# A change to a kernel

A Trainium2 kernel in raw Bass. Each change is traced through the code before it is run; then its result is given, and at the end why.

## The inputs

From the reference program:

~~~python
D_MODEL = 1024
BATCH = 1
SEQ = 1024
DEPTH = 2
D_MIX = D_MODEL
HEAD_DIM = 64
D_M = D_MIX // 4
M_HEADS = D_M // HEAD_DIM
M_CHUNK = 64
D_A = D_MIX // 4
A_HEADS = D_A // HEAD_DIM
IDX_HEADS = 4
IDX_DIM = 64
TOPK_MAX = 256
Q_BLOCK = 128
D_S = D_MIX // 2
S_HEADS = D_S // HEAD_DIM
S_GROUPS = 2
S_STATE = 128
S_CONV = 4
S_CHUNK = 64
CONV_DIM = D_S + 2 * S_GROUPS * S_STATE
ROPE_THETA = 500000.0
ROPE_DIM = HEAD_DIM // 4
D_FF = -(-8 * D_MODEL // (3 * 256)) * 256
EPS = 1e-6
N_IN = (4 * D_M + 2 * M_HEADS) + (3 * D_A + IDX_HEADS * IDX_DIM + IDX_DIM + IDX_HEADS) + (D_S + CONV_DIM + S_HEADS)
kernel_name = "hymba_style_mlstm_dsa_ssd_hybrid"
_drawn_inputs = setup_inputs
def setup_inputs(seed: int = 0) -> dict:
    key = jax.random.key(seed)
    ks = jax.random.split(key, 18)
    f32 = jnp.float32
    nrm = lambda k, shape, s: jax.random.normal(k, shape, f32) * s
    x = jax.random.normal(ks[0], (BATCH, SEQ, D_MODEL), f32)
    positions = jnp.broadcast_to(jnp.arange(SEQ, dtype=jnp.int32), (BATCH, SEQ))
    norm_w = 1.0 + nrm(ks[1], (DEPTH, 4, D_MODEL), 0.02)
    w_in = nrm(ks[2], (DEPTH, D_MODEL, N_IN), D_MODEL ** -0.5)
    i_bias = nrm(ks[3], (DEPTH, M_HEADS), 0.1)
    f_bias = jax.random.uniform(ks[4], (DEPTH, M_HEADS), f32, 3.0, 6.0)
    mlstm_gate_bias = jnp.concatenate([i_bias, f_bias], axis=-1)
    mlstm_norm_w = 1.0 + nrm(ks[5], (DEPTH, D_M), 0.02)
    conv_w = nrm(ks[6], (DEPTH, S_CONV, CONV_DIM), S_CONV ** -0.5)
    conv_b = nrm(ks[7], (DEPTH, CONV_DIM), 0.02)
    dt0 = jnp.exp(jax.random.uniform(ks[8], (DEPTH, S_HEADS), f32, math.log(1e-3), math.log(1e-1)))
    dt_bias = dt0 + jnp.log(-jnp.expm1(-dt0))
    a_log = jnp.log(jax.random.uniform(ks[9], (DEPTH, S_HEADS), f32, 1.0, 16.0))
    d_skip = 1.0 + nrm(ks[10], (DEPTH, S_HEADS), 0.1)
    ssd_norm_w = 1.0 + nrm(ks[11], (DEPTH, D_S), 0.02)
    w_out = nrm(ks[12], (DEPTH, D_MIX, D_MODEL), D_MIX ** -0.5)
    w_gate = nrm(ks[13], (DEPTH, D_MODEL, D_FF), D_MODEL ** -0.5)
    w_up = nrm(ks[14], (DEPTH, D_MODEL, D_FF), D_MODEL ** -0.5)
    w_down = nrm(ks[15], (DEPTH, D_FF, D_MODEL), D_FF ** -0.5)
    return {"x": x, "positions": positions, "norm_w": norm_w, "w_in": w_in,
            "mlstm_gate_bias": mlstm_gate_bias, "mlstm_norm_w": mlstm_norm_w,
            "conv_w": conv_w, "conv_b": conv_b, "dt_bias": dt_bias, "a_log": a_log,
            "d_skip": d_skip, "ssd_norm_w": ssd_norm_w, "w_out": w_out,
            "w_gate": w_gate, "w_up": w_up, "w_down": w_down}
def setup_inputs(seed=0):
    import zlib
    import numpy as np
    out = dict(_drawn_inputs(seed))
    spreads = {}
    factors = {}
    for name, (base, spread) in spreads.items():
        noise = np.random.default_rng([zlib.crc32(name.encode()), seed]).standard_normal(out[name].shape)
        drawn = base * np.exp(spread * noise) if base else spread * noise
        out[name] = __import__('jax').numpy.asarray(drawn.astype(out[name].dtype))
    for name, factor in factors.items():
        out[name] = (out[name] * factor).astype(out[name].dtype)
    return out
~~~

## The kernel

This version passes the check below. Parts that the changes do not touch are left out, as marked.

~~~python
from contextlib import ExitStack
import numpy as np
import concourse.bass as bass
from concourse import mybir
F32 = mybir.dt.float32
F32R = mybir.dt.float32r
F16 = mybir.dt.float16
U8 = mybir.dt.uint8
I32 = mybir.dt.int32
ACT = mybir.ActivationFunctionType
ALU = mybir.AluOpType
AX = mybir.AxisListType
P = 128
D = 1024
S = 1024
DEPTH = 2
KT = D // P
NT = S // P
PLACES = 3
assert (NT - 2) % PLACES == 0
HALF = 512
HD = 64
MH = 4
AH = 4
SH = 8
SG = 2
DFF = 2816
FB = DFF // 256
# ... lines 29 to 35 stand in the diff
C_AQ, C_AK, C_AV = 1032, 1288, 1544
C_IQ, C_IK, C_IW = 1800, 2056, 2120
# ... lines 38 to 40 left out
U_XBC, U_SZ, U_MO, U_MQ, U_MK, U_MV = 10, 18, 22, 24, 26, 28
N_PROJ = 30
UNIT_COL = {}
for _u0, _c0, _n in ((U_IQ, C_IQ, 2), (U_AK, C_AK, 2), (U_AV, C_AV, 2), (U_AQ, C_AQ, 2), (U_XBC, C_XBC, 8),
                     (U_SZ, C_SZ, 4), (U_MQ, C_MQ, 2), (U_MK, C_MK, 2), (U_MV, C_MV, 2), (U_MO, C_MO, 2)):
# ... lines 46 to 56 left out
        self.sem, self.per_layer = sem, per_layer
# ... lines 58 to 81 left out
def build(nc, x, positions, norm_w, w_in, gate_b, m_norm_w, conv_w, conv_b, dt_bias, a_log, d_skip, s_norm_w,
# ... lines 83 to 87 left out
    with ctx:
        def sb(name, shape, dt=F32, stack=ctx):
            return stack.enter_context(nc.sbuf_tensor(name, shape, dt))
# ... lines 91 to 95 left out
        ps = ctx.enter_context(nc.psum_tensor("ps", [P, 8, HALF], F32))
# ... lines 97 to 111 left out
        width = [(c + 1) * P for c in range(NT)]
# ... lines 113 to 115 left out
        gcol = mb("gcol", [P, NT, 4, MH])
        scol = mb("scol", [P, NT, 4, SH])
        iwc = mb("iwc", [P, NT, AH])
        decm = mb("decm", [P, 2, NT])
        decs = mb("decs", [P, SH, NT])
# ... lines 121 to 125 left out
        ak = ab("ak", [P, 2, S])
        aq = ab("aq", [P, 2, S])
# ... lines 128 to 135 left out
        tap = [ab(f"tap{k}", [P, S]) for k in range(4)]
        kth = ab("kth", [P, NT - 2])
# ... lines 138 to 197 left out
        pj = sig("pj", 4 * FB)
        half_pj = sig("half_pj", 2 * N_PROJ)
# ... lines 200 to 207 stand in the diff
        aux_free = [sig(f"aux_free{s}", (n_aux + 1 - s) // 2) for s in range(2)]
        bias_step = sig("bias_step", 1)
# ... lines 210 to 213 left out
        rope_p = sig("rope_p", 3 * 4)
        acc = sig("acc", NT * AH)
        masked = sig("masked", NT)
        selected = sig("selected", NT - 2)
        taps = sig("taps", 4 * 8)
        conv = sig("conv", 3 * 8)
# ... lines 220 to 238 left out
        with nc.Block() as block:
            @block.sync
            def _(sp):
                sp.dma_start(cst[:, :], table).then_inc(const_in.sem, 16)
                sp.dma_start(smr[:, :].bitcast(I32), positions.broadcast_to([P, S])).then_inc(const_in.sem, 16)
# ... lines 244 to 251 left out
            def _(v):
                ang, turns, half = tap[0], tap[1], tap[2]
                v.wait_ge(const_in.sem, 32)
                v.tensor_copy(ang[:, :], smr[:, :].bitcast(I32)).then_inc(rot_step.sem, 1)
# ... lines 256 to 258 left out
                v.tensor_scalar(turns[:, :], ang[:, :], float(1 / (2 * np.pi)), 12582912.0, ALU.mult, ALU.add).then_inc(rot_step.sem, 1)
                v.wait_ge(rot_step.sem, 3)
                v.tensor_scalar(turns[:, :], turns[:, :], 12582912.0, None, ALU.subtract).then_inc(rot_step.sem, 1)
                for i, part in enumerate(TWO_PI_PARTS):
                    v.wait_ge(rot_step.sem, 4 + i)
                    v.scalar_tensor_tensor(out=ang[:, :], in0=turns[:, :], scalar=-part, in1=ang[:, :],
                                           op0=ALU.mult, op1=ALU.add).then_inc(rot_step.sem, 1)
# ... lines 266 to 268 left out
                v.tensor_scalar(cosf[:, :], half[:, :], -2.0, 1.0, ALU.mult, ALU.add).then_inc(rot_step.sem, 1)
            @block.scalar
            def _(act):
                act.wait_ge(rot_step.sem, 8)
                act.activation(sinf[:, :], tap[0][:, :], ACT.Sin).then_inc(rot_act.sem, 1)
                act.activation(tap[2][:, :], tap[0][:, :], ACT.Sin, scale=0.5).then_inc(rot_act.sem, 1)
                act.wait_ge(rot_act.sem, 2)
                act.activation(tap[2][:, :], tap[2][:, :], ACT.Square).then_inc(rot_act.sem, 1)
        for L in range(DEPTH):
# ... lines 278 to 284 left out
            lg, pt, oatt = [iq[:, 0], iq[:, 1]], [ik[:, :], smw[:, :, :].rearrange("p k n -> p (k n)")], [cosf[:, 0:AH * HD], cosf[:, AH * HD:2 * AH * HD]]
            mx, nb, sm_, rs = 32, 36, 40, 48
            N_PAIRS = NT * AH
            cols_full = sig("cols_full", 3)
            cols_out = sig("cols_out", 3)
            pair01 = ps[:, 0:2, :].rearrange("p a b -> p (a b)")
            pair23 = ps[:, 2:4, :].rearrange("p a b -> p (a b)")
            c_clear = sig("c_clear", 4)
            c_qk = sig("c_qk", N_PAIRS)
            c_max = sig("c_max", N_PAIRS)
            c_bias = sig("c_bias", N_PAIRS)
            c_exp = sig("c_exp", N_PAIRS)
            c_turn = sig("c_turn", N_PAIRS)
            c_pt = sig("c_pt", N_PAIRS)
            c_pv = sig("c_pv", N_PAIRS)
            c_out = sig("c_out", 2 * NT)
            c_cat = sig("c_cat", NT)
# ... lines 302 to 307 stand in the diff
                def _(sp):
                    def x_tile(t):
                        if t >= 2:
                            sp.wait_ge(*aux_full[aux(("norm", t - 2))[0]](L, aux(("norm", t - 2))[1] + 1))
                        sp.dma_start(tap[t % 2][:, :], out[t * P:(t + 1) * P, :]).then_inc(xa_in[t % 2].sem, 16)
                    def unit(u):
                        if u >= 3:
                            sp.wait_ge(*w_lo(L, u - 1))
                        dst = tiles(raw[u % 2][:, :])
                        if u == U_IK:
                            for j in range(2):
                                sp.dma_start(dst[:, :, HD * j:HD * (j + 1)], row(L, w_in_v)[0, :, :, C_IK:C_IK + HD])\
                                  .then_inc(raw_in[u % 2].sem, 16)
                        else:
                            c0 = UNIT_COL[u]
                            sp.dma_start(dst, row(L, w_in_v)[0, :, :, c0:c0 + P]).then_inc(raw_in[u % 2].sem, 16)
# ... lines 324 to 349 left out
                def _(pool):
# ... lines 351 to 359 left out
                    def rotate(i):
                        u, dst = rope_tiles[i]
                        n = 3 * (i - 3)
                        pool.wait_ge(*evicted(u))
                        pool.tensor_tensor(dst, stage[u % 2][:, 3:], cosf[:, :], ALU.mult).then_inc(rope_p.sem, 1)
                        pool.wait_ge(*copied(("rope", i)))
                        pool.tensor_tensor(tap[3][:, :], tap[3][:, :], sinf[:, :], ALU.mult).then_inc(rope_p.sem, 1)
# ... lines 367 to 374 stand in the diff
                    lo(0)
                    lo(1)
                    for u in range(N_PROJ):
                        if u + 2 < N_PROJ:
# ... lines 379 to 383 left out
                    for c in range(KEPT):
# ... lines 385 to 388 left out
                def _(act):
                    def hi(u):
# ... lines 391 to 398 left out
                        act.activation(whi[u % 2][:, :], src, ACT.Copy).then_inc(w_hi.sem, 1)
                    def stat(t):
# ... lines 401 to 404 left out
                        act.activation(tap[2][:, :], tap[t % 2][:, :], ACT.Square, accum_out=small[:, s:s + 1]).then_inc(a_stat.sem, 1)
# ... lines 406 to 409 left out
                    def norm_hi(t):
                        s, n, bank = aux(("norm", t))
                        act.wait_ge(*aux_full[s](L, n + 1))
                        act.activation(act_hi[:, :, t * P:(t + 1) * P], tiles(bank), ACT.Copy).then_inc(a_hi.sem, 1)
                    def evac(u, half):
                        cols = slice(half * HALF, (half + 1) * HALF)
                        if u == U_SM:
                            act.wait_ge(*par_in(L, 16 * 13))
                            act.wait_ge(*projected(u, half))
                            act.activation(smr[:, cols], ps[:, half, :], ACT.Identity, bias=bcol[:, 0:1]).then_inc(half_ev.sem, 1)
                            return
                        v = u - 2
                        if half == 0:
                            if v in rope_of:
                                i = rope_of[v]
                                act.wait_ge(*(rope_v(L, 3 * i + 3) if i < 3 else rope_p(L, 3 * (i - 3) + 3)))
# ... lines 426 to 441 left out
                    def rope_copy(i):
                        s, n, bank = aux(("rope", i))
                        act.wait_ge(*aux_full[s](L, n + 1))
                        if i >= 1:
                            act.wait_ge(*(rope_v(L, 3 * i) if i <= 3 else rope_p(L, 3 * (i - 3))))
                        act.activation(tap[3][:, :], bank, ACT.Copy).then_inc(aux_free[s].sem, 1)
                    def columns(name, dst, src):
                        s, n, bank = aux(name)
                        act.wait_ge(*aux_full[s](L, n + 1))
                        act.activation(dst, src(bank), ACT.Copy).then_inc(aux_free[s].sem, 1)
# ... lines 452 to 454 left out
                    def conv_silu(u):
                        act.wait_ge(*conv(L, 3 * (u - U_XBC) + 3))
                        act.activation(stage[u % 2][:, 3:], tap[0][:, :], ACT.Silu).then_inc(csilu.sem, 1)
                        act.wait_ge(*csilu(L, u - U_XBC + 1))
                        spill_unit(u)
                    def conv_taps(u):
                        act.wait_ge(*evicted(u))
                        if u == U_XBC:
                            act.wait_ge(*copied("cw"))
                            act.wait_ge(*rope_p(L, 12))
                            act.wait_ge(*acc(L, NT * AH))
                        for k in range(4):
                            act.activation(tap[k][:, :], stage[u % 2][:, k:k + S], ACT.Identity,
                                           bias=convc[:, u - U_XBC, 4:5] if k == 3 else 0.0,
                                           scale=convc[:, u - U_XBC, k:k + 1]).then_inc(taps.sem, 1)
# ... lines 470 to 480 left out
                    def whole(u):
                        evac(u, 0)
                        evac(u, 1)
                        if u + 2 < N_PROJ:
                            hi(u + 2)
                    def relu(m):
                        s, n, bank = aux(("idx", m))
                        w = width[m // AH]
                        act.wait_ge(*aux_full[s](L, n + 1))
                        if m >= 2:
# ... lines 491 to 497 stand in the diff
                            rope_copy(rope_of[v])
                        if v in (U_AV, U_AV + 1):
                            columns(("av", v - U_AV), avr[:, :, P * (v - U_AV):P * (v - U_AV + 1)], tiles)
                    def exps(m):
                        c, h = divmod(m, AH)
# ... lines 503 to 505 left out
                        act.activation(lg[m % 2][:, 0:width[c]], lg[m % 2][:, 0:width[c]], ACT.Exp,
                                       bias=small[:, nb + m % 2:nb + m % 2 + 1], scale=HD ** -0.5,
                                       accum_out=small[:, sm_ + AH * (c % 2) + h:sm_ + AH * (c % 2) + h + 1]).then_inc(c_exp.sem, 1)
                    def turned_out(m):
# ... lines 510 to 512 left out
                        act.activation(pt[m % 2][:, 0:width[m // AH]],
                                       ps[:, 4:6, :].rearrange("p a b -> p (a b)")[:, 0:width[m // AH]],
                                       ACT.Copy).then_inc(c_pt.sem, 1)
                    def hi_rows(c):
                        act.wait_ge(*c_cat(L, c + 1))
                        dst = kept(c) if c < KEPT else act_hi[:, 2:4, c * P:(c + 1) * P]
                        act.activation(dst, tiles(ps[:, 6 + c % 2, 256:512]), ACT.Copy).then_inc(c_hi.sem, 1)
                    def kept_hi(c):
# ... lines 521 to 526 stand in the diff
                            turned_out(k - 2)
                        if k < N_PAIRS:
# ... lines 529 to 536 stand in the diff
                        if k == 11:
                            act.wait_ge(*rows_v(L, 2))
                            act.activation(t2, t1, ACT.Ln).then_inc(rows_a.sem, 1)
                        if k == 15:
                            act.wait_ge(*rows_v(L, 16))
                            act.activation(t1[32:36], t1[32:36], ACT.Exp).then_inc(rows_a.sem, 1)
                            act.activation(t1[64:68], t1[64:68], ACT.Exp).then_inc(rows_a.sem, 1)
                            act.activation(t1[96:100], t1[96:100], ACT.Exp, scale=-1.0).then_inc(rows_a.sem, 1)
                            act.activation(dec_row, dec_row, ACT.Exp).then_inc(rows_a.sem, 1)
                        if k == 17:
                            act.wait_ge(*rows_v(L, 22))
# ... lines 548 to 566 stand in the diff
                    whole(2)
                    rope_copy(0)
                    whole(3)
                    rope_copy(1)
                    evac(4, 0)
# ... lines 572 to 578 stand in the diff
                        relus(q + 1)
                        relus(q + 2)
                        evac(u, 1)
# ... lines 582 to 588 stand in the diff
                            conv_silu(u - 1)
                        if U_XBC <= u < U_XBC + 8:
                            conv_taps(u)
                        if u >= U_SZ:
# ... lines 593 to 599 stand in the diff
                        attend(k + 2)
                        evac(u, 1)
                        if u + 2 < N_PROJ:
                            hi(u + 2)
# ... lines 604 to 611 stand in the diff
                        act.sem_inc(act_fin.sem, 1)
                @block.tensor
                def _(pe):
                    def quarter(u, q):
                        half, s = q // 2, u % 2
                        if q == 0:
                            pe.wait_ge(*w_lo(L, u + 1))
                        if q % 2 == 0 and u >= 1:
                            pe.wait_ge(*evicted(u - 1, half))
                        wh, wl = tiles(whi[s][:, :]), tiles(wlo[s][:, :])
                        cols = slice(half * HALF, (half + 1) * HALF)
                        for k in range(4 * (q % 2), 4 * (q % 2) + 4):
                            for m, (w, a) in enumerate(((wh, act_hi), (wh, act_lo), (wl, act_hi))):
                                mm = pe.matmul(ps[:, half, :], w[:, k], a[:, k, cols],
                                               start=(k == 0 and m == 0), stop=(k == KT - 1 and m == 2))
                        if q % 2 == 1:
                            mm.then_inc(half_pj.sem, 1)
# ... lines 629 to 667 left out
                    def index(m):
                        c, h = divmod(m, AH)
                        s, bank = take(("idx", m))
                        q0 = HD * (h % 2)
                        for b0 in range(0, width[c], HALF):
                            b1 = min(b0 + HALF, width[c])
                            mm = pe.matmul(bank[:, b0:b1], iq[q0:q0 + HD, h // 2, c * P:(c + 1) * P],
# ... lines 675 to 681 stand in the diff
                            swap_halves(rope_of[v])
                        if v in (U_AV, U_AV + 1):
                            pe.wait_ge(*evicted(v))
                            turn(("av", v - U_AV), stage[v % 2][:, 3:])
                    def logits(m):
                        c, h = divmod(m, AH)
                        q = slice(HD * (h % 2), HD * (h % 2) + HD)
# ... lines 689 to 699 stand in the diff
                        c = m // AH
                        pe.wait_ge(*c_exp(L, m + 1))
                        if m >= 1:
                            pe.wait_ge(*c_pt(L, m))
                        for j in range(c + 1):
                            mm = pe.transpose(ps[:, 4 + j // 4, (j % 4) * P:(j % 4 + 1) * P], lg[m % 2][:, j * P:(j + 1) * P], ident)
                        mm.then_inc(c_turn.sem, 1)
                    def values(m):
                        c, h = divmod(m, AH)
# ... lines 709 to 711 left out
                        if h == 0 and c >= 2 + KEPT:
                            pe.wait_ge(*c_lo(L, c - 1 - KEPT))
# ... lines 714 to 717 left out
                    def cat_turn(c):
                        pe.wait_ge(*c_out(L, 2 * c + 2))
                        for i in range(2):
                            mm = pe.transpose(ps[:, 6 + c % 2, 256 + i * P:256 + (i + 1) * P], oatt[c % 2][:, i * P:(i + 1) * P], ident)
                        mm.then_inc(c_cat.sem, 1)
                    def row_columns(src):
                        for j in range(NT):
                            mm = pe.transpose(tiles(pair01)[:, j], src[:, j * P:(j + 1) * P], ident)
                        mm.then_inc(cols_full.sem, 1)
                    def attend(k):
                        if k >= 3:
                            values(k - 3)
                        if 2 <= k < N_PAIRS + 2:
                            turn_weights(k - 2)
                        if k < N_PAIRS:
# ... lines 733 to 747 stand in the diff
                                          start=True, stop=True)
                            for h in range(SH):
                                mm = pe.matmul(pair01[:, 16 + 8 * h:24 + 8 * h], cst[0:SH, K_SEL + P * h:K_SEL + P * (h + 1)], al_row,
                                               start=True, stop=True)
                            mm.then_inc(cols_full.sem, 1)
                    quarter(4, 0)
                    quarter(4, 1)
                    swap_halves(2)
# ... lines 756 to 774 stand in the diff
                def _(v):
                    v.wait_ge(*par_in(L, 16 * 13))
                    def normalise(t):
                        v.wait_ge(*a_stat(L, 3 * t + 3))
                        v.scalar_tensor_tensor(out=tap[t % 2][:, :], in0=tap[t % 2][:, :],
# ... lines 780 to 792 left out
                    for i in range(3):
                        u, dst = rope_tiles[i]
                        v.wait_ge(*evicted(u))
                        v.tensor_tensor(dst, stage[u % 2][:, 3:], cosf[:, :], ALU.mult).then_inc(rope_v.sem, 1)
                        v.wait_ge(*copied(("rope", i)))
                        v.tensor_tensor(tap[3][:, :], tap[3][:, :], sinf[:, :], ALU.mult).then_inc(rope_v.sem, 1)
                        v.wait_ge(*rope_v(L, 3 * i + 2))
                        v.tensor_tensor(dst, dst, tap[3][:, :], ALU.add).then_inc(rope_v.sem, 1)
                    v.wait_ge(*copied("iw"))
                    for m in range(NT * AH):
                        c, h = divmod(m, AH)
                        sc = score[:, sbase[c]:sbase[c] + width[c]]
                        v.wait_ge(*copied(("idx", m)))
# ... lines 806 to 808 left out
                        else:
                            v.wait_ge(*acc(L, m))
                            v.scalar_tensor_tensor(out=sc, in0=src, scalar=iwc[:, c, h:h + 1], in1=sc,
                                                   op0=ALU.mult, op1=ALU.add).then_inc(acc.sem, 1)
                    for c in range(NT):
                        diag = score[:, sbase[c] + c * P:sbase[c] + width[c]]
                        v.wait_ge(*acc(L, (c + 1) * AH))
                        v.tensor_tensor(diag, diag, cst[:, K_NEG:K_NEG + P], ALU.add).then_inc(masked.sem, 1)
                    v.wait_ge(*masked(L, NT))
                    for c in range(2):
                        n = score[:, sbase[c]:sbase[c] + width[c]]
# ... lines 820 to 823 left out
                    def maximum(m):
                        c, h = divmod(m, AH)
                        if h == 0 and c >= 2:
                            v.wait_ge(*selected(L, c - 1))
                        v.wait_ge(*c_qk(L, m + 1))
# ... lines 829 to 835 stand in the diff
                        v.tensor_scalar(small[:, nb + m % 2:nb + m % 2 + 1], small[:, mx + m % 2:mx + m % 2 + 1],
                                        -(HD ** -0.5), None, ALU.mult).then_inc(c_bias.sem, 1)
                    def rows_out(c):
                        v.wait_ge(*c_pv(L, AH * (c + 1)))
                        if c >= 2:
                            v.wait_ge(*c_cat(L, c - 1))
                        v.reciprocal(small[:, rs:rs + AH], small[:, sm_ + AH * (c % 2):sm_ + AH * (c % 2) + AH]).then_inc(c_out.sem, 1)
                        v.wait_ge(*c_out(L, 2 * c + 1))
                        v.tensor_tensor(heads(oatt[c % 2], HD), heads(ps[:, 6 + c % 2, 0:256], HD),
                                        small[:, rs:rs + AH].rearrange("p (h e) -> p h e", e=1).broadcast_to([P, AH, HD]),
                                        ALU.mult).then_inc(c_out.sem, 1)
                    def lo_rows(c):
                        v.wait_ge(*c_hi(L, c + 1))
                        v.tensor_tensor(act_lo[:, 2:4, c * P:(c + 1) * P], ps[:, 6 + c % 2, 256:512].rearrange("p (k n) -> p k n", n=P),
# ... lines 850 to 897 left out
                    def attend(m):
                        maximum(m)
                        if m % AH == 3 and m >= 7:
                            rows_out((m - 7) // AH)
                        if m % AH == 2 and m >= 10 + AH * KEPT:
                            lo_rows((m - 10) // AH)
                        if m == 8:
                            v.wait_ge(*csilu(L, 8))
                            then(v.scalar_tensor_tensor(out=t0, in0=smr[:, :], scalar=-1.0, in1=smr[:, :], op0=ALU.mult, op1=ALU.max))
                        if m == 10:
                            v.wait_ge(*rows_a(L, 1))
                            gates_log()
                        if m == 12:
                            gates_m()
                        if m == 14:
                            gates_m_rows()
                        if m == 16:
                            gates_s()
                        if m == 18:
                            gates_s_rows()
                    v.memset(small[:, 60:61], 0.0)
                    blocks = range(2, NT)
                    of = lambda c: score[:, sbase[c]:sbase[c] + width[c]]
# ... lines 921 to 931 stand in the diff
                    v.tensor_scalar(short, held[:, :], float(TOPK), -1.0, ALU.is_lt, ALU.mult)
                    v.drain()
# ... lines 934 to 939 stand in the diff
                        if b:
                            v.scalar_tensor_tensor(out=bits, in0=bits, scalar=1 << (b - 1), in1=short,
                                                   op0=ALU.bitwise_xor, op1=ALU.bitwise_xor)
# ... lines 943 to 952 stand in the diff
                        v.drain()
                        v.tensor_tensor_scan(nth, eq, eq, 0.0, ALU.add, ALU.max)
                        v.drain()
                        v.scalar_tensor_tensor(out=eq, in0=nth, scalar=at(held, c), in1=eq, op0=ALU.is_le, op1=ALU.mult)
                        v.drain()
# ... lines 958 to 964 stand in the diff
                            attend(c * AH + h)
# ... lines 966 to 1014 left out
            with nc.Block() as block:
# ... lines 1016 to 1032 left out
                def _(pool):
# ... lines 1034 to 1038 left out
                    def step(c, s, n):
# ... lines 1040 to 1050 left out
                        pool.tensor_tensor(wk[:, :, :], heads(mk, HD), of(gcol, 2, MH, HD), ALU.mult).then_inc(weighted.sem, 1)
# ... lines 1052 to 1054 left out
                        pool.tensor_tensor(xdt[:, :, :], xr, of(scol, 3, SH, HD), ALU.mult).then_inc(weighted.sem, 1)
# ... lines 1056 to 1061 left out
                        pool.tensor_tensor(xw[:, :, :], xr, of(scol, 2, SH, HD), ALU.mult).then_inc(weighted.sem, 1)
# ... lines 1063 to 1170 left out
                def _(act):
                    act.preload_act_table_set("natural_log_exp_and_others")
                    def rows(c, s):
                        for b, (dst, src) in enumerate((
# ... lines 1175 to 1179 left out
                            act.activation(dst, src, ACT.Copy).then_inc(rowed.sem, 1)
# ... lines 1181 to 1185 left out
                    def hi(c):
                        now = slice(c * P, (c + 1) * P) if isinstance(c, int) else bass.ds(c * P, P)
                        act.wait_ge(*gated(L, c + 1))
                        act.activation(act_hi[:, 0:2, now], catf[:, :, :], ACT.Copy).then_inc(cat_hi.sem, 1)
                        act.wait_ge(*cat_ps(L, 2 * c + 2))
                        act.activation(act_hi[:, 4:8, now], tiles(bank(4)), ACT.Copy).then_inc(cat_hi.sem, 1)
# ... lines 1192 to 1207 left out
                def _(v):
# ... lines 1209 to 1235 left out
                    def step(c, s, n):
# ... lines 1237 to 1264 left out
                        for p in range(2):
                            for e in range(2):
                                q = slice(HD * e, HD * e + HD)
                                v.scalar_tensor_tensor(
# ... lines 1269 to 1271 left out
                                    op0=ALU.mult, op1=ALU.add).then_inc(m_state.sem, 1)
# ... lines 1273 to 1292 left out
                        v.tensor_tensor(smem[:, :, :], smem[:, :, :],
                                        decs[:, :, at].broadcast_to([P, SH, HD]), ALU.mult).then_inc(s_state.sem, 1)
                        v.wait_ge(*s_state(L, 2 * c + 1))
                        v.tensor_tensor(smem[:, :, :], smem[:, :, :], heads(bank(7), HD), ALU.add).then_inc(s_state.sem, 1)
# ... lines 1297 to 1301 left out
                        for g in range(SG):
                            yg = y[:, 4 * g:4 * g + 4].rearrange("p a b -> p (a b)")
                            v.tensor_tensor_reduce(catr[:, 256 * (1 + g):256 * (2 + g)], yg, yg, 1.0, 0.0,
                                                   ALU.mult, ALU.add, small[:, S_SS + g:S_SS + g + 1]).then_inc(s_v.sem, 1)
# ... lines 1306 to 1339 left out
            with nc.Block() as block:
# ... lines 1341 to 1408 left out
                def _(act):
                    act.preload_act_table_set("natural_log_exp_and_others")
                    for k in range(KT):
                        act.wait_ge(*wo_ready(k))
                        act.activation(wohi[:, k], wo_place[k][:, :], ACT.Copy).then_inc(w_hi.sem, 1)
                    for s in range(2):
                        act.wait_ge(*raw_in[s](L, ff_in(U_FF + s, s)))
                        act.activation(whi[s][:, :], raw[s][:, :], ACT.Copy).then_inc(w_hi.sem, 1)
                    def hi(t):
                        act.wait_ge(*d_turn(L, t + 1))
                        act.activation(act_hi[:, :, t * P:(t + 1) * P], tiles(turn_bank(t)), ACT.Copy).then_inc(d_hi.sem, 1)
# ... lines 1420 to 1430 left out
                def _(v):
# ... lines 1432 to 1440 left out
                    for t in range(NT):
# ... lines 1442 to 1447 left out
                        v.tensor_tensor(xres[s][:, :], xres[s][:, :], mixn[s][:, :], ALU.add).then_inc(d_x.sem, 1)
# ... lines 1449 to 1468 left out
            with nc.Block() as block:
                @block.sync
                def _(sp):
                    def load(u, s, src, tiled):
                        sp.wait_ge(*w_lo(L, u - 1))
                        dst = tiles(raw[s][:, :]) if tiled else raw[s][:, :]
                        sp.dma_start(dst, src).then_inc(raw_in[s].sem, 16)
# ... lines 1476 to 1503 left out
                def _(pool):
# ... lines 1505 to 1531 left out
                    for t in range(NT):
                        pool.wait_ge(*e_yn(L, t + 1))
                        pool.wait_ge(*e_in[t % 2](L, 16 * (NT // 2)))
                        pool.tensor_tensor(resid[t], resid[t], yacc[:, t], ALU.add).then_inc(e_x.sem, 1)
                @block.scalar
                def _(act):
                    def ring_hi(u, s, hi_t):
                        act.wait_ge(*raw_in[s](L, ff_in(u, s)))
                        act.activation(hi_t[s][:, :], raw[s][:, :], ACT.Copy).then_inc(w_hi.sem, 1)
# ... lines 1541 to 1545 left out
                    def hid_hi(b, j, p):
                        act.wait_ge(*hidden(L, 2 * b + j + 1))
                        act.activation(hhi[p][:, j], hf[:, :], ACT.Copy).then_inc(h_hi.sem, 1)
# ... lines 1549 to 1615 left out
                def _(v):
# ... lines 1617 to 1622 left out
                    def add_tile(b, t):
# ... lines 1624 to 1626 left out
                        v.tensor_tensor(yacc[:, t], yacc[:, t], turn_bank(t), ALU.add).then_inc(y_add.sem, 1)
                    def add(b):
# ... lines 1629 to 1661 left out
~~~

## The check

Each version is built for the chip and then run in the instruction-level simulator with its race detector on. The run must end, and the outputs must be finite and agree with the reference within bounds. A version can fail by a data race, a semaphore race, a deadlock, NaN or inf, wrong values, a read of memory that it has not written, or a refusal by the build. The simulator fills memory that was never written with NaN and refuses most reads of bytes that still belong to an earlier tile.

## Change 1, to the kernel above

~~~diff
--- before.py
+++ after.py
@@ -29,7 +29,9 @@
 TOPK = 256
 EPS = 1e-6
 NEG = -1e30
-KEPT = 4
+KEPT = 6
+EARLY = 8
+U_EARLY = 20
 TWO_PI_PARTS = (6.28125, 0.0019350051879882812, 3.0198e-07)
 C_MQ, C_MK, C_MV, C_MO = 0, 256, 512, 768
 C_MI, C_MF = 1024, 1028
@@ -200,8 +202,9 @@
         half_ev = sig("half_ev", 2 * N_PROJ)
         spilled = [sig(f"spilled{s}", 16 * 10) for s in range(2)]
         aux_names = ["cw"] + [("norm", t) for t in range(NT)] + ["iw", ("rope", 0), ("rope", 1), ("rope", 2)]
-        aux_names += [("idx", m) for m in range(12)] + [("rope", 3)] + [("idx", m) for m in range(12, 24)] + [("rope", 4)]
-        aux_names += [("idx", m) for m in range(24, NT * AH)] + [("av", 0), ("av", 1), ("rope", 5), ("rope", 6)]
+        for _m, _after in ((0, ("rope", 3)), (8, ("rope", 4)), (16, ("av", 0)), (24, ("av", 1))):
+            aux_names += [("idx", _m + _i) for _i in range(8)] + [_after]
+        aux_names += [("rope", 5), ("rope", 6)]
         aux_at = {name: i for i, name in enumerate(aux_names)}
         n_aux = len(aux_names)
         aux_full = [sig(f"aux_full{s}", (n_aux + 1 - s) // 2) for s in range(2)]
@@ -302,6 +305,7 @@
             c_hi = sig("c_hi", NT)
             c_lo = sig("c_lo", NT - KEPT)
             c_kept = sig("c_kept", KEPT)
+            dots = lambda m: pair23 if m >= 4 * AH else ps[:, 2 + m % 2, :]
             kept = lambda c: tiles(score[:, sbase[c]:sbase[c] + 2 * P] if c else sinf[:, HALF:HALF + 2 * P])
             with nc.Block() as block:
                 @block.sync
@@ -367,8 +371,9 @@
                         pool.wait_ge(*rope_p(L, n + 2))
                         pool.tensor_tensor(dst, dst, tap[3][:, :], ALU.add).then_inc(rope_p.sem, 1)
                     def conv_sum(j):
+                        pool.wait_ge(*taps(L, 4 * j + 2))
+                        pool.tensor_tensor(tap[0][:, :], tap[0][:, :], tap[1][:, :], ALU.add).then_inc(conv.sem, 1)
                         pool.wait_ge(*taps(L, 4 * j + 4))
-                        pool.tensor_tensor(tap[0][:, :], tap[0][:, :], tap[1][:, :], ALU.add).then_inc(conv.sem, 1)
                         pool.tensor_tensor(tap[2][:, :], tap[2][:, :], tap[3][:, :], ALU.add).then_inc(conv.sem, 1)
                         pool.wait_ge(*conv(L, 3 * j + 2))
                         pool.tensor_tensor(tap[0][:, :], tap[0][:, :], tap[2][:, :], ALU.add).then_inc(conv.sem, 1)
@@ -491,7 +496,7 @@
                             act.wait_ge(*acc(L, m - 1))
                         act.activation(tap[m % 2][:, 0:w], bank[:, 0:w], ACT.Relu).then_inc(aux_free[s].sem, 1)
                     def relus(q):
-                        for m in range(3 * q, min(3 * q + 3, NT * AH)):
+                        for m in range(2 * q, 2 * q + 2):
                             relu(m)
                     def extras(v):
                         if v in rope_of and v > U_IQ + 1:
@@ -521,6 +526,18 @@
                         act.wait_ge(*projected(N_PROJ - 1))
                         act.wait_ge(*c_hi(L, c + 1))
                         act.activation(act_hi[:, 2:4, c * P:(c + 1) * P], kept(c), ACT.Copy).then_inc(c_kept.sem, 1)
+                    def rows_columns_out(n):
+                        act.wait_ge(*cols_full(L, n))
+                        if n == 1:
+                            act.activation(gcol[:, :, :, :], pair01.rearrange("p (c q r) -> p c q r", q=4, r=32)[:, :, :, 0:MH], ACT.Copy)\
+                               .then_inc(cols_out.sem, 1)
+                        if n == 2:
+                            act.activation(scol[:, :, :, :], pair01.rearrange("p (c q r) -> p c q r", q=4, r=32)[:, :, :, 0:SH], ACT.Copy)\
+                               .then_inc(cols_out.sem, 1)
+                        if n == 3:
+                            act.activation(decm[:, :, :], pair01[:, 0:16].rearrange("p (k n) -> p k n", n=NT), ACT.Copy)
+                            act.activation(decs[:, :, :], pair01[:, 16:80].rearrange("p (k n) -> p k n", n=NT), ACT.Copy)\
+                               .then_inc(cols_out.sem, 1)
                     t0, t1, t2, t3 = rows_t
                     def attend(k):
                         if 2 <= k < N_PAIRS + 2:
@@ -529,8 +546,9 @@
                             exps(k)
                         if k % AH == 1 and k >= 9:
                             hi_rows((k - 9) // AH)
-                        if 24 <= k < 24 + KEPT:
-                            kept_hi(k - 24)
+                        if N_PAIRS <= k < N_PAIRS + KEPT // 2:
+                            kept_hi(2 * (k - N_PAIRS))
+                            kept_hi(2 * (k - N_PAIRS) + 1)
                         if k == 9:
                             act.wait_ge(*rows_v(L, 1))
                             act.activation(t0, t0, ACT.Exp, scale=-1.0).then_inc(rows_a.sem, 1)
@@ -548,19 +566,8 @@
                             act.activation(t3[0:SH], t3[0:SH], ACT.Exp).then_inc(rows_a.sem, 1)
                             act.activation(t2[32:40], arow[0:SH], ACT.Exp).then_inc(rows_a.sem, 1)
                             act.activation(al_row, arow[0:SH, P - 1::P], ACT.Exp).then_inc(rows_a.sem, 1)
-                        if k == 30:
-                            act.wait_ge(*cols_full(L, 1))
-                            act.activation(gcol[:, :, :, :], pair01.rearrange("p (c q r) -> p c q r", q=4, r=32)[:, :, :, 0:MH], ACT.Copy)\
-                               .then_inc(cols_out.sem, 1)
-                        if k == 32:
-                            act.wait_ge(*cols_full(L, 2))
-                            act.activation(scol[:, :, :, :], pair01.rearrange("p (c q r) -> p c q r", q=4, r=32)[:, :, :, 0:SH], ACT.Copy)\
-                               .then_inc(cols_out.sem, 1)
-                        if k == 34:
-                            act.wait_ge(*cols_full(L, 3))
-                            act.activation(decm[:, :, :], pair01[:, 0:16].rearrange("p (k n) -> p k n", n=NT), ACT.Copy)
-                            act.activation(decs[:, :, :], pair01[:, 16:80].rearrange("p (k n) -> p k n", n=NT), ACT.Copy)\
-                               .then_inc(cols_out.sem, 1)
+                        if k > N_PAIRS:
+                            rows_columns_out(k - N_PAIRS)
                     whole(0)
                     whole(1)
                     columns("iw", iwc[:, :, :], lambda b: tiles(b)[:, :, R_IW:R_IW + AH])
@@ -572,7 +579,7 @@
                     rope_copy(2)
                     evac(4, 1)
                     hi(6)
-                    for u in range(5, 8):
+                    for u in range(5, 9):
                         q = 4 * (u - 5)
                         relus(q)
                         evac(u, 0)
@@ -582,7 +589,10 @@
                         hi(u + 2)
                         relus(q + 3)
                         extras(u - 1)
-                    for u in range(8, U_MQ):
+                    for u in range(9, U_MQ):
+                        if u >= U_EARLY:
+                            attend(2 * (u - U_EARLY))
+                            attend(2 * (u - U_EARLY) + 1)
                         whole(u)
                         extras(u - 1)
                         if U_XBC <= u - 1 < U_XBC + 8:
@@ -593,7 +603,7 @@
                             act.wait_ge(*evicted(u))
                             spill_unit(u)
                     for u in range(U_MQ, N_PROJ):
-                        k = 4 * (u - U_MQ)
+                        k = EARLY + 4 * (u - U_MQ)
                         attend(k)
                         evac(u, 0)
                         attend(k + 1)
@@ -604,8 +614,9 @@
                         act.wait_ge(*evicted(u))
                         spill_unit(u)
                         attend(k + 3)
-                    for k in range(4 * (N_PROJ - U_MQ), N_PAIRS + 3):
+                    for k in range(EARLY + 4 * (N_PROJ - U_MQ), N_PAIRS + 3):
                         attend(k)
+                    rows_columns_out(3)
                     hi_rows(NT - 1)
                     for s in range(2):
                         act.wait_ge(*spilled[s](L, 160))
@@ -675,7 +686,7 @@
                                            ik[q0:q0 + HD, b0:b1], start=True, stop=True)
                         mm.then_inc(aux_full[s].sem, 1)
                     def indices(q):
-                        for m in range(3 * q, min(3 * q + 3, NT * AH)):
+                        for m in range(2 * q, 2 * q + 2):
                             index(m)
                     def extras(v):
                         if v in rope_of and v > U_IQ + 1:
@@ -689,11 +700,12 @@
                         if m == 0:
                             pe.wait_ge(*copied(aux_names[-1]))
                             pe.wait_ge(*copied(aux_names[-2]))
-                        else:
-                            pe.wait_ge(*c_max(L, m))
+                        elif m >= 2:
+                            pe.wait_ge(*c_max(L, m if c >= 4 else m - 1))
+                        dst = dots(m)
                         for b0 in range(0, width[c], HALF):
                             b1 = min(b0 + HALF, width[c])
-                            mm = pe.matmul(pair23[:, b0:b1], aq[q, h // 2, c * P:(c + 1) * P], ak[q, h // 2, b0:b1],
+                            mm = pe.matmul(dst[:, b0:b1], aq[q, h // 2, c * P:(c + 1) * P], ak[q, h // 2, b0:b1],
                                            start=True, stop=True)
                         mm.then_inc(c_qk.sem, 1)
                     def turn_weights(m):
@@ -733,15 +745,15 @@
                             logits(k)
                         if k % AH == 0 and k >= 8:
                             cat_turn((k - 8) // AH)
-                        if k == 29:
+                        if k == N_PAIRS:
                             pe.wait_ge(*rows_v(L, 24))
                             pe.wait_ge(*rows_a(L, 9))
                             pe.wait_ge(*evicted(N_PROJ - 1))
                             row_columns(rows_t[1])
-                        if k == 31:
+                        if k == N_PAIRS + 1:
                             pe.wait_ge(*cols_out(L, 1))
                             row_columns(rows_t[2])
-                        if k == 33:
+                        if k == N_PAIRS + 2:
                             pe.wait_ge(*cols_out(L, 2))
                             for p in range(2):
                                 pe.matmul(pair01[:, 8 * p:8 * p + 8], cst[0:MH, K_PAIR + P * p:K_PAIR + P * (p + 1)], dec_row,
@@ -756,19 +768,26 @@
                     quarter(4, 2)
                     quarter(4, 3)
                     pe.wait_ge(*rope_v(L, 9))
-                    for u in range(5, 8):
+                    for u in range(5, 9):
                         for q in range(4):
                             quarter(u, q)
                             indices(4 * (u - 5) + q)
                         extras(u - 1)
-                    for u in range(8, U_MQ):
+                    for u in range(9, U_EARLY):
                         project(u)
                         extras(u - 1)
+                    for u in range(U_EARLY, U_MQ):
+                        attend(2 * (u - U_EARLY))
+                        quarter(u, 0)
+                        attend(2 * (u - U_EARLY) + 1)
+                        quarter(u, 1)
+                        quarter(u, 2)
+                        quarter(u, 3)
                     for u in range(U_MQ, N_PROJ):
                         for q in range(4):
                             quarter(u, q)
-                            attend(4 * (u - U_MQ) + q)
-                    for k in range(4 * (N_PROJ - U_MQ), N_PAIRS + 3):
+                            attend(EARLY + 4 * (u - U_MQ) + q)
+                    for k in range(EARLY + 4 * (N_PROJ - U_MQ), N_PAIRS + 3):
                         attend(k)
                     cat_turn(NT - 1)
                 @block.vector
@@ -829,7 +848,7 @@
                         if m >= 2:
                             v.wait_ge(*c_turn(L, m - 1))
                         v.memset(small[:, 61:62], 0.0)
-                        v.tensor_tensor_reduce(lg[m % 2][:, 0:width[c]], pair23[:, 0:width[c]],
+                        v.tensor_tensor_reduce(lg[m % 2][:, 0:width[c]], dots(m)[:, 0:width[c]],
                                                score[:, sbase[c]:sbase[c] + width[c]], 1.0, -3.4e38, ALU.add, ALU.max,
                                                small[:, mx + m % 2:mx + m % 2 + 1]).then_inc(c_max.sem, 1)
                         v.wait_ge(*c_max(L, m + 1))
@@ -921,11 +940,12 @@
                     order = sinf[:, 0:HALF].bitcast(F16)
                     tie = lambda c: ties[:, sbase[c] - sbase[2]:sbase[c] - sbase[2] + width[c]]
                     at = lambda t, c: t[:, c - 2:c - 1]
-                    bits, short = kth[:, :].bitcast(I32), ps[:, 7, 0:NT - 2].bitcast(I32)
+                    bits, short = kth[:, :].bitcast(I32), ps[:, 5, 0:NT - 2].bitcast(I32)
                     def count(op):
                         for c in blocks:
                             v.tensor_scalar(tie(c), of(c), at(kth, c), 0.0, op, ALU.add, accum_out=at(held, c))
                         v.drain()
+                    FIRST = 32 - EARLY + 1
                     v.memset(kth[:, :], 0.0)
                     v.drain()
                     count(ALU.is_ge)
@@ -934,6 +954,8 @@
                     v.tensor_scalar(bits, short, 1 << 30, None, ALU.bitwise_xor)
                     v.drain()
                     for b in range(30, -1, -1):
+                        if 31 - b == FIRST:
+                            v.wait_ge(*rope_p(L, 12))
                         count(ALU.is_ge)
                         v.tensor_scalar(short, held[:, :], float(TOPK), float(1 << b), ALU.is_lt, ALU.mult)
                         v.drain()
@@ -943,10 +965,11 @@
                         else:
                             v.tensor_tensor(bits, bits, short, ALU.bitwise_xor)
                         v.drain()
+                        if 31 - b >= FIRST:
+                            attend(31 - b - FIRST)
                     count(ALU.is_gt)
                     v.tensor_scalar(held[:, :], held[:, :], -1.0, float(TOPK), ALU.mult, ALU.add)
                     v.drain()
-                    v.wait_ge(*rope_p(L, 12))
                     def choose(c):
                         sc, eq, nth = of(c), tie(c), order[:, 0:width[c]]
                         v.tensor_scalar(eq, sc, at(kth, c), None, ALU.is_equal)
@@ -958,7 +981,9 @@
                         v.scalar_tensor_tensor(out=sc, in0=sc, scalar=at(kth, c), in1=eq, op0=ALU.is_gt, op1=ALU.add)
                         v.drain()
                         v.tensor_scalar(sc, sc, 1.0, -NEG, ALU.subtract, ALU.mult).then_inc(selected.sem, 1)
-                    for c in range(NT):
+                    attend(EARLY - 1)
+                    choose(2)
+                    for c in range(2, NT):
                         if c + 1 in blocks:
                             choose(c + 1)
                         for h in range(AH):
~~~

### Trace

1. The hunks in order.
- Constants: `KEPT` 4→6, new `EARLY = 8`, `U_EARLY = 20`.
- `aux_names`: `rope 3`, `rope 4`, `av 0`, `av 1` each follow eight `idx` names; the order of PE and ScalarE aux work.
- `dots`: logits for m < 16 go to bank 2 + m%2, later ones to `pair23`.
- `conv_sum`: the first add needs two taps only.
- ScalarE: `relus` two per call; `rows_columns_out` moved to k = 33, 34 and after the loop; `kept_hi` at k = 32..34; loops over u reshaped.
- PE: `indices` two per call; `logits` waits; column turns at k = 32..34; early `attend` at u = 20..23.
- VectorE: `dots(m)` read; `short` from PSUM bank 7 to bank 5; `attend(0..6)` inside the search, `attend(7)` after it; the `rope_p` wait moved; `choose(2)` before the last loop, which starts at 2.

2. Aux order. Is the list the order in which PE issues? The unit layout gives IK = 1, IQ = 2, 3, AK = 4, 5, AV = 6, 7, AQ = 8, 9. At u = 5 `indices(0..3)` cover m = 0..7, then `extras(4)` is rope 3; u = 6: m = 8..15, rope 4; u = 7: 16..23, av 0; u = 8: 24..31, av 1; u = 9: rope 5; u = 10: rope 6. That equals the list. ScalarE's `relus(q)`..`relus(q+3)` and `extras(u - 1)` run the same way, so slots agree.

3. Slots by number. cw 0, norms 1..8, iw 9, ropes 10..12, idx 0..7 at 13..20, rope 3 at 21, idx 8..15 at 22..29, rope 4 at 30, idx at 31..38, av 0 at 39, idx 24..31 at 40..47, av 1 at 48, rope 5 at 49, rope 6 at 50: 51 names. `(n_aux + 1 - s) // 2` gives 26 and 25, so the slot is the index mod 2. idx 31 and rope 5 use slot 1; av 1 and rope 6 use slot 0.

4. Attend schedule. PE: u = 20..23 issue k = 0..7, u = 24..29 issue 8..31, then 32..34. ScalarE has the same k. VectorE: 31 - b ≥ 25 means b = 6..0, giving `attend(0..6)`, then `attend(7)`, then c = 2..7, m = 8..31. Could it lock? `attend(7)` calls `rows_out(0)`, needing c_pv = 4; PE issues `values(3)` in `attend(6)`, needing c_exp(4), from c_bias(4), posted at VectorE's fourth attend. The chain moves forward.

5. Columns. PE k = 32 posts cols_full 1; at k = 33 PE waits cols_out 1, which ScalarE posts in its `attend(33)`, after `turned_out(31)`, whose `turn_weights(31)` PE issued earlier in that same attend, before the wait. At k = 34 cols_out 2 is met likewise; the third runs after the loop. No cycle.

6. `KEPT = 6`. Kept rows land in score of chunk c (for c = 0 in sinf, from column 512) at `hi_rows(c)`, k = 4c + 9, after c_cat(c + 1), which needs all four heads' output; the score reads of that chunk precede it. `kept_hi(5)` at k = 34 needs c_hi 6, posted at k = 29. `hi_rows(6)` writes act_hi at k = 33, after ScalarE's evacuation of all units in its own stream. In `values`, c ≥ 8 never occurs. The tail of `lo_rows` for c = 6, 7 lies in left-out lines. Nothing wrong shows.

7. `logits` double buffer. For m = 2 the wait is c_max(1): bank 2's reader m = 0 is done. For m = 3, c_max(2) frees bank 3. For m = 16, c_max(16) frees both before `pair23`. Widths for c ≤ 3 are at most 512, one bank. Closed.

8. `conv_sum`. Its first add waits taps 4j + 2, i.e. tap 0 and tap 1 complete; the second waits 4j + 4. conv still reaches 3j + 2 before the sum. Closed.

9. The moved `rope_p` wait. `order` in sinf is first written in `choose(2)`, after FIRST; `oatt` in cosf first in `attend(7)`, also after. `lg` in iq is written only after c_qk(1), which follows all index matmuls on PE. Closed.

10. Now `short = ps[:, 5, 0:NT - 2]`. Who else uses bank 5 while the search runs? In the old code `short` sat in bank 7. Early `values` for c = 1 write bank 6 + 1 = 7, so bank 7 is no longer free during the search, which explains the move. In bank 5, `turn_weights` for m < 8 has j ≤ 1 and writes bank 4 only; so the attention itself stays off bank 5 until m = 16.

11. Does an aux slot cover bank 5? The definition of `aux` is left out. Each slot holds 1024 fp32, since `rope_copy` fills `tap[3][:, :]`, [P, 1024], from `bank`: two banks. Banks 0 and 1 are the projection's (`ps[:, half, :]`). The old search used bank 7 while slots 0 and 1 still served av and rope 5, 6, with nothing printed ordering them, so the pair 6, 7 was not a slot. That leaves 2, 3 and 4, 5; `logits(0)` waiting for the last two aux names to be copied, before banks 2, 3 and 4 are used, agrees. So bank 5 is in a slot, and both slots have later users.

12. Is there an order? The search begins after `masked(L, NT)`, i.e. after acc 32, which implies idx 31 was copied. Then VectorE computes `count`, writes `short`, reads it, 31 times over, and no printed wait occurs until 31 - b == 25. PE, on the other side, runs `project(9)` and then `swap_halves` for rope 5 into the slot, and rope 6 at u = 10. The waits there concern `w_lo`, evictions and aux_free, none of which VectorE's search posts. Even if slot 1 were banks 2, 3, av 1 and rope 6 would use the other pair.

13. Timing. One count covers widths 384..1024, 4224 elements; the Trainium skill puts VectorE at about one fp32 element per cycle at 0.96 GHz, or two in its best fp32 mode, so the search up to FIRST takes tens of microseconds. Units 9 and 10 fall within reach of that. PE writes and ScalarE reads of bank 5 are thus unordered with VectorE's `short` accesses. The Trainium skill's PSUM page says two engines in one bank × quadrant at once raise a collision, and that engine accesses need a semaphore; TensorE would also overwrite columns 0..5, the very `short` words, and `short` could spoil the rope tile. The moved `rope_p(12)` wait comes 24 iterations too late for the earlier `short` accesses.

14. Weighing. Everything else closed. The bank 5 access by VectorE before rope 5 and rope 6 are copied lacks any order on every schedule; only the slot's bank number is inferred. A race report is forecast before wrong selection values would be compared.

Verdict before the run: it fails with a data race (chance of passing: 14 in 100).

### Result

The version failed with a data race.

~~~text
PsumBankConflict: PSUM bank conflict (core 0): DVE WRITE(ps) and the earlier PE WRITE(ps) both use PSUM bank 5, partitions 0-31, and nothing orders them: the earlier instruction is PE instruction #636 and engine DVE is only synchronized with PE instructions through #578.
Prior Instruction I-1833 :  PE Matmult out=[dt.float32@ps_set+2560:[[4096, 128], [1, 512]]] in=[dt.float32@stage0_set+515:[[1027, 128], [1, 512]], dt.float32@cst_set+384:[[2817, 128], [1, 128]]] start_tensor_calc=True stop_tensor_calc=True tile_size=(128, 128) tile_position=(0, 0)  update:S[aux_full1]++1
Current Instruction I-3558 : DVE TensorScalarPtr out=[dt.int32@ps_set+2560:[[4096, 128], [1, 6]]] in=[dt.float32@held_set:[[6, 128], [1, 6]], 256, -1] op0=AluOpType.is_lt reverse0=False op1=AluOpType.mult reverse1=False apply_transpose=False is_tensor_scalar_addr=False is_scalar_tensor_tensor=False is_tensor_tensor_scan=False negate_second_output=False 
~~~

## Trying a fix

Steps 10 to 13 found this: ps_set+2560 is bank 5, column 0; PE #636 is the swap for `("rope", 5)`, posting aux_full1, and DVE, synchronized through #578, writes `short`. Bank 7 is needed by early `values`, so `short` goes to idle SBUF here: `lg[1]`, past column 512.

~~~diff
--- before.py
+++ after.py
@@ -941,5 +941,5 @@
                     tie = lambda c: ties[:, sbase[c] - sbase[2]:sbase[c] - sbase[2] + width[c]]
                     at = lambda t, c: t[:, c - 2:c - 1]
-                    bits, short = kth[:, :].bitcast(I32), ps[:, 5, 0:NT - 2].bitcast(I32)
+                    bits, short = kth[:, :].bitcast(I32), lg[1][:, HALF:HALF + NT - 2].bitcast(I32)
                     def count(op):
                         for c in blocks:
~~~

The index matmuls reading `iq` precede the search through the copies of idx 30 and 31. Attends 0 to 7 touch at most 256 columns of `lg[1]`; columns 512 to 517 are next written at m = 17, by VectorE after the search. The drains stay. Risks are a left-out user of `iq` in that interval, or another fault that the bank conflict hid, such as the unprinted `lo_rows` tail; the first is unlikely. Chance of passing: 80 in 100.

The patched version passed the check.

The run confirms that no conflict remains; the patched version was not run on a chip. The patch cures the fault: `short` leaves PSUM, and the attends in the search stay. No other place needs the same mend. That `iq` was idle rested partly on left-out lines.

## Why change 1 failed

The deciding rule, from the Trainium skill's PSUM page, is that accesses of two engines to one bank and quadrant must be ordered, whichever words they touch. Before the change, `short` in bank 7 was safe because every attend of VectorE came after the search, and PE's `values` could not pass `c_exp` without them.

A run on a chip could go wrong: an overlap raises `PSUM_COLLISION`, and even separated accesses can overwrite the `short` words or rope 5's tile. Not run on a chip.

The trace in hindsight. The forecast was right. Steps 10 to 12 decided it. Step 11 inferred the slots, since `aux` is left out; the message's `aux_full1` settles that slot 1 holds bank 5. Rope 6, which steps 12 and 14 name beside rope 5, is in slot 0 by step 3, so it does not meet `short` in bank 5.

Step 12, "writes `short`, reads it, 31 times over": one write precedes the loop, so there are 32, and the reported one is that first. Step 13, "tens of microseconds": 25 counts of 4224 elements take 110 µs at one element per cycle. Each count has `accum_out`, and the SBUF page leaves that form of `tensor_scalar` out of the two-port modes, so "two in its best fp32 mode" does not apply; the conclusion is unchanged.

Step 2's unit numbers rest partly on left-out lines. The PE count fits them: 8 transposes of av 1, 48 matmuls of unit 9 and 2 of rope 5 make the 58 from #578 to #636. Step 6 left the `lo_rows` tail open; the patched version passed with it.

To carry over. When scratch moves to another PSUM bank, list every other engine's accesses to that bank in the same quadrants over the scratch's whole life, and check that each is ordered with every scratch access, the first write included.
